# A change to a kernel

A Trainium2 kernel in Tile. Each change is traced through the code before it is run; then its result is given, and at the end why.

## The inputs

From the reference program:

~~~python
D_MODEL = 1024
BATCH = 1
SEQ = 256
DEPTH = 2
N_EVEN = (DEPTH + 1) // 2
N_ODD = DEPTH // 2
GLA_HEADS = 4
GLA_DK = 64
GLA_DV = 128
GLA_GATE_RANK = 16
GLA_GATE_TAU = 16.0
GLA_CHUNK = 64
DSA_HEADS = 4
DSA_HEAD_DIM = 128
IDX_HEADS = 8
IDX_DIM = 64
DSA_TOPK = 256
POOL_WINDOWS = (2, 4, 8, 16)
POOL_GROUPS = 4
POOL_CH = 128
SB_HEADS = 4
SB_HEAD_DIM = 128
BLOCK_Q = 128
ROPE_THETA = 10000.0
NORM_EPS = 1e-6
D_FF = ((8 * D_MODEL + 3 * 256 - 1) // (3 * 256)) * 256
AB_SPLITS = (GLA_HEADS * GLA_DK, GLA_HEADS * GLA_DK, GLA_HEADS * GLA_DV, GLA_GATE_RANK,
             GLA_HEADS * GLA_DV,
             DSA_HEADS * DSA_HEAD_DIM, DSA_HEADS * DSA_HEAD_DIM, DSA_HEADS * DSA_HEAD_DIM,
             IDX_HEADS * IDX_DIM, IDX_DIM, IDX_HEADS)
AB_IN = sum(AB_SPLITS)
D_MIX_AB = GLA_HEADS * GLA_DV + DSA_HEADS * DSA_HEAD_DIM
CD_SPLITS = (POOL_GROUPS * POOL_CH, SB_HEADS * SB_HEAD_DIM, SB_HEADS * SB_HEAD_DIM,
             SB_HEADS * SB_HEAD_DIM)
def setup_inputs(seed=0):
    out = dict(first_inputs(seed))
    for name, value in second_inputs(seed + 1).items():
        if name != "x":
            out[name + "_2"] = value
    return out
def setup_inputs(seed=0):
    import zlib
    import numpy as np
    out = dict(_drawn_inputs(seed))
    spreads = {}
    factors = {'gla_gate_b': 8.0,
     'dsa_q_norm': 5.413,
     'dsa_k_norm': 6.76,
     'sb_q_norm': 5.036,
     'sb_k_norm': 4.875,
     'lambda_q1_2': 6.035,
     'lambda_k1_2': 5.227,
     'lambda_q2_2': 2.91,
     'attn_subln_g_2': 4.968,
     'ffn_norm_g_2': 4.506,
     'final_norm_g_2': 2.716}
    for name, (base, spread) in spreads.items():
        noise = np.random.default_rng([zlib.crc32(name.encode()), seed]).standard_normal(out[name].shape)
        drawn = base * np.exp(spread * noise) if base else spread * noise
        out[name] = __import__('jax').numpy.asarray(drawn.astype(out[name].dtype))
    for name, factor in factors.items():
        out[name] = (out[name] * factor).astype(out[name].dtype)
    return out
~~~

## The kernel

This version passes the check below. Parts that the changes do not touch are left out, as marked.

~~~python
from contextlib import ExitStack
import numpy as np
import concourse.bass as bass
import concourse.tile as tile
from concourse import mybir
from concourse._compat import with_exitstack
F32 = mybir.dt.float32
F32R = mybir.dt.float32r
I32 = mybir.dt.int32
AF = mybir.ActivationFunctionType
ALU = mybir.AluOpType
AX = mybir.AxisListType
PSUM = bass.MemoryType.PSUM
P = 128
D = 1024
KD = 8
S = 256
DFF = 2816
KF = DFF // P
NEXP = 16
CAP = 34
NM = 16
L2 = S + NM
EPS = 1e-6
NEG = -1e30
TAKEN = -2e30
def _constants():
# ... lines 28 to 31 left out
    parts = {}
# ... lines 33 to 35 left out
    parts["ge"] = (i >= j)
    parts["ones"] = np.ones((P, P))
    parts["gb"] = (same & (i <= j)) / 16.0
    parts["gm"] = same * ((i <= j).astype(np.float64) - (i <= mid)) / 16.0
    parts["gl"] = (same & (i > j)) / 16.0
    parts["sel4"] = np.repeat(((r % 32) == 0)[:, None], P, axis=1)
    rot = np.zeros((P, P))
    for m in range(P):
        if m % 64 < 32:
            rot[m + 32, m] = -1.0
        else:
            rot[m - 32, m] = 1.0
    parts["rot"] = rot
    inv = (10000.0 ** (-(np.arange(64) / 64.0))).astype(np.float32)
    parts["invf"] = np.repeat(inv[None, :], P, axis=0)
    parts["iota1"] = np.repeat(np.arange(1, CAP + 1)[None, :], P, axis=0)
    offs, arrs = {}, []
    for which, names in enumerate((("ident", "lt", "ones", "rot", "iota1"),
                                   ("sel4", "ge", "gt", "gb", "gm", "gl", "invf"))):
        at = 0
        for n in names:
            offs[n] = (which, at, parts[n].shape[1])
            at += parts[n].shape[1]
        arrs.append(np.concatenate([np.asarray(parts[n], np.float32) for n in names], axis=1))
    inv2 = (10000.0 ** (-(np.arange(0, 64, 2) / 64.0))).astype(np.float32)
# ... lines 61 to 72 left out
        np.concatenate([band0, band1], axis=2).reshape(P, 4 * 384))
CONST, COFF, ROPE2, BAND = _constants()
VCOLS = {"c": (0, 8), "mn0": (8, 8), "fn0": (16, 8), "mn1": (24, 8), "fn1": (32, 8), "mn2": (40, 8),
         "pscale": (48, 4), "sbq": (52, 1), "sbk": (53, 1), "conv": (54, 12), "ab0": (66, 48), "ab1": (114, 48), "fn2": (162, 8)}
NVC = 170
ROWS = {"out_norm": (0, 128), "dq": (128, 128), "dk": (256, 128), "subln": (384, 128), "ffn2": (512, 1024),
        "final": (1536, 1024), "g00": (2560, 1024), "g10": (3584, 1024), "g01": (4608, 1024), "g11": (5632, 1024),
        "lam": (6656, 256)}
NROW = 6912
def _pack(v):
    a = {k: np.asarray(x) for k, x in v.items()}
    def cols(x):
        return x.reshape(-1, P).T
    def wchunks(w, n):
        k = w.shape[0] // P
        return w.reshape(k, P, w.shape[1] // n, n).transpose(2, 1, 0, 3)
# ... lines 89 to 91 left out
    vec = [cols(a["c"][0]), cols(a["mix_norm"][0]), cols(a["ffn_norm"][0]), cols(a["mix_norm"][1]),
           cols(a["ffn_norm"][1]), cols(a["mix_norm_g_2"][0]), cols(a["pool_scale"][0]), cols(a["sb_q_norm"][0]),
           cols(a["sb_k_norm"][0]), cols(a["conv_w_2"][0].reshape(-1)), cols(a["ada_b"][0]), cols(a["ada_b"][1]),
           cols(a["ffn_norm_g_2"][0])]
    out["vec"] = np.concatenate(vec, axis=1)
    rows = [a["gla_out_norm"][0], a["dsa_q_norm"][0], a["dsa_k_norm"][0], a["attn_subln_g_2"][0], a["ffn_norm_g_2"][0],
            a["final_norm_g_2"], a["ada_b"][0, 2048:3072], a["ada_b"][0, 5120:6144], a["ada_b"][1, 2048:3072],
            a["ada_b"][1, 5120:6144], a["lambda_q1_2"][0], a["lambda_k1_2"][0], a["lambda_q2_2"][0],
            a["lambda_k2_2"][0]]
    out["rows"] = np.concatenate([x.reshape(-1) for x in rows])
    out["ada"] = a["ada_w"].reshape(2, 2, 4, P, 6, 2, 512).transpose(0, 4, 5, 1, 3, 2, 6)
    w = a["ab_w_in"][0]
    out["abs"] = wchunks(np.concatenate([w[:, 3600:3664], w[:, 3664:3672], w[:, 1024:1040]], axis=1), 88)[0]
    order = [slice(3088, 3600), slice(1552, 2064), slice(2064, 2576), slice(2576, 3088), slice(0, 512),
             slice(512, 1024), slice(1040, 1552)]
    out["abw"] = np.stack([wchunks(w[:, s], 512)[0] for s in order])
    out["abo"] = wchunks(a["ab_w_out"][0], 1024)
# ... lines 109 to 128 left out
def tile_kernel(ctx: ExitStack, tc: tile.TileContext, A: dict, out: bass.AP, dbg=None):
    nc = tc.nc
    dbg = dbg or {}
    def dump(name, ap):
        if name in dbg:
            nc.gpsimd.dma_start(dbg[name], ap)
    def pool(name, bufs=1, **kw):
        return tc.tile_pool(name=name, bufs=bufs, reuse_waits="tile", **kw)
    con = ctx.enter_context(tc.tile_pool(name="con", bufs=1))
    small = ctx.enter_context(tc.tile_pool(name="small", bufs=4))
    xt = con.tile([P, 2, D], F32, name="xt")
    vec = con.tile([P, NVC], F32, name="vec")
    cst0 = con.tile([P, CONST[0].shape[1]], F32, name="cst0")
    csts = [cst0, None]
    nc.scalar.dma_start(vec, A["vec"])
    nc.scalar.dma_start(cst0, A["cst"])
    nc.scalar.dma_start(xt, A["x"])
    def C(n):
        which, o, w = COFF[n]
        return csts[which][:, o:o + w]
    def V(n):
        o, w = VCOLS[n]
        return vec[:, o:o + w]
    def row_src(n, parts=P):
        o, w = ROWS[n]
        ap = A["rows"]
        return bass.AP(tensor=ap.tensor, offset=ap.offset + o, ap=[[0, parts], [1, w]])
    def load_row(p, n, name, parts=P, **kw):
        t = p.tile([parts, ROWS[n][1]], F32, name=name, **kw)
        nc.scalar.dma_start(t, row_src(n, parts))
        return t
    ident = C("ident")
    mhalf = con.tile([P, 8], F32, name="mhalf")
    nc.gpsimd.memset(mhalf, -0.5)
    def rstd_of(ss, n, width, gain=None, parts=P):
        m = small.tile([P, 8], F32, name="rs_m")
        nc.vector.tensor_scalar(m[:parts, :n], ss, 1.0 / width, EPS, op0=ALU.mult, op1=ALU.add)
        r = small.tile([P, 8], F32, name="rs_r")
        nc.gpsimd.tensor_tensor(r[:parts, :n], m[:parts, :n], mhalf[:parts, :n], ALU.pow)
        if gain is not None:
            nc.vector.tensor_scalar(r[:parts, :n], r[:parts, :n], gain, None, op0=ALU.mult)
        return r[:parts, :n]
    def run_block1():
        with ExitStack() as b1:
            adap = b1.enter_context(pool("adap", 3))
            hp = b1.enter_context(pool("hp", 1))
            rawp = b1.enter_context(pool("rawp", 3))
            wsp = b1.enter_context(pool("wsp", 3))
            b1p = b1.enter_context(pool("b1p", 1))
            psm = b1.enter_context(pool("psm", 4, space=PSUM))
            pst = b1.enter_context(pool("pst", 2, space=PSUM))
            psa = b1.enter_context(pool("psa", 2, space=PSUM))
            csts[1] = b1p.tile([P, CONST[1].shape[1]], F32, name="cst1")
            nc.scalar.dma_start(csts[1], A["cst1"])
            def load_raw(src):
                t = rawp.tile([P, 4096], F32, name="raw")
                v = t[:, :src.shape[1] * src.shape[2]]
                nc.sync.dma_start(v.rearrange("p (a b) -> p a b", a=src.shape[1]), src)
                return v
            def split(raw):
                n = raw.shape[1]
                hi = wsp.tile([P, 1024], F32R, name="whi")
                lo = wsp.tile([P, 1024], F32R, name="wlo")
                nc.scalar.copy(hi[:, :n], raw)
                nc.vector.tensor_tensor(lo[:, :n], raw, hi[:, :n].bitcast(F32), ALU.subtract)
                return hi[:, :n], lo[:, :n]
            def mm3(ps, xh, xl, wh, wl, first, last):
                nc.tensor.matmul(ps, xh, wh, start=first, stop=False)
                nc.tensor.matmul(ps, xh, wl, start=False, stop=False)
                nc.tensor.matmul(ps, xl, wh, start=False, stop=last)
            TS = [slice(tt * P, (tt + 1) * P) for tt in range(2)]
            def linear(hh, hl, raw, width, evac):
                ps = [psm.tile([P, 512], F32, name="mm") for _ in range(2)]
                for pc in range(4):
                    wh, wl = split(raw[:, pc * 2 * width:(pc + 1) * 2 * width])
                    for tt in range(2):
                        for q in range(2):
                            k = pc * 2 + q
                            sl = slice(q * width, (q + 1) * width)
                            mm3(ps[tt][:, :width], hh[:, k, TS[tt]], hl[:, k, TS[tt]], wh[:, sl], wl[:, sl],
                                k == 0, k == KD - 1)
                for tt in range(2):
                    evac(tt, ps[tt])
            def linear_out(act, src, ks, g):
                ps = [[psm.tile([P, 512], F32, name="mm") for _ in range(2)] for _ in range(2)]
                todo = []
                def run(items, tt):
                    for k, wh, wl in items:
                        ah, al = act(k)
                        for n in range(2):
                            sl = slice(n * 512, (n + 1) * 512)
                            mm3(ps[tt][n], ah[:, TS[tt]], al[:, TS[tt]], wh[:, sl], wl[:, sl],
                                k == ks[0], k == ks[-1])
                for i, k in enumerate(ks):
                    if i % 4 == 0:
                        raw = load_raw(src[:, k:k + min(4, len(ks) - i)])
                    todo.append((k, *split(raw[:, (i % 4) * 1024:(i % 4 + 1) * 1024])))
                    if i < len(ks) - 3 or i == len(ks) - 1:
                        for tt in range(2):
                            run(todo, tt)
                        todo = []
                for tt in range(2):
                    for n in range(2):
                        sl = slice(n * 512, (n + 1) * 512)
                        y = b1p.tile([P, 512], F32, name="y_g")
                        nc.vector.tensor_tensor(y, ps[tt][n], g[:, sl], ALU.mult)
                        nc.vector.tensor_tensor(xt[:, tt, sl], xt[:, tt, sl], y, ALU.add)
            csil = b1p.tile([P, KD], F32, name="csil")
            nc.scalar.activation(csil, V("c"), AF.Silu)
            crep = b1p.tile([P, KD, 32], F32, name="crep")
            nc.vector.tensor_copy(crep, csil[:, :, None].to_broadcast([P, KD, 32]))
            mod = {}
            def ada(layer, part):
                is_gate = part in (2, 5)
                if is_gate:
                    g = mod[layer, part] = b1p.tile([P, D], F32, name=f"grow{layer}{part}", tag=f"grow{part}")
                    nc.scalar.dma_start(g, row_src(f"g{0 if part == 2 else 1}{layer}"))
                else:
                    t = mod[layer, part] = b1p.tile([P, KD], F32, name=f"mod{layer}{part}")
                    pc = pst.tile([P, 512], F32, name="tr")
                for half in range(2):
                    pa = psa.tile([P, 512], F32, name="ps_ada", tag="sa")
                    for rnd in range(2):
                        raw = adap.tile([P, 4, 512], F32, name="raw_a")
                        nc.sync.dma_start(raw, A["ada"][layer, part, half, rnd])
                        for grp in range(4):
                            nc.tensor.matmul(pa[grp * 32:(grp + 1) * 32, :], crep[:, rnd * 4 + grp, :], raw[:, grp],
                                             start=rnd == 0, stop=rnd == 1)
                    sa = b1p.tile([P, 512], F32, name="ada_sb")
                    nc.scalar.copy(sa, pa)
                    if is_gate:
                        pb = psa.tile([P, 512], F32, name="ps_adb", tag="sa")
                        nc.tensor.matmul(pb, C("sel4"), sa, start=True, stop=True)
                        nc.vector.tensor_tensor(g[:, half * 512:(half + 1) * 512], pb,
                                                g[:, half * 512:(half + 1) * 512], ALU.add)
                    else:
                        for q in range(4):
                            nc.tensor.matmul(pc[:, half * 4 + q:half * 4 + q + 1], sa[:, q * P:(q + 1) * P],
                                             C("sel4")[:, 0:1], start=True, stop=True)
                if not is_gate:
                    bias = V(f"ab{layer}")[:, part * 8:part * 8 + 8]
                    nc.vector.tensor_tensor(t, pc[:, :8], bias, ALU.add)
                    if part in (1, 4):
                        w = V(f"{'mn' if part == 1 else 'fn'}{layer}")
                        nc.vector.scalar_tensor_tensor(t, t, 1.0, w, op0=ALU.add, op1=ALU.mult)
            def norm_T(layer, which):
                a, b = mod[layer, 1 if which == 0 else 4], mod[layer, 0 if which == 0 else 3]
                hh = hp.tile([P, KD, S], F32R, name="hT_hi")
                hl = hp.tile([P, KD, S], F32R, name="hT_lo")
                with ExitStack() as nx:
                    np_ = nx.enter_context(pool("np", 2))
                    for tt in range(2):
                        xs = np_.tile([P, D], F32, name="xs")
                        ss = small.tile([P, 1], F32, name="nss")
                        nc.scalar.activation(xs, xt[:, tt], AF.Square, accum_out=ss)
                        r = rstd_of(ss, 1, D)
                        nc.vector.tensor_scalar(xs, xt[:, tt], r, None, op0=ALU.mult)
                        for k0 in (0, 4):
                            tr = pst.tile([P, 512], F32, name="tr")
                            for q in range(4):
                                nc.tensor.transpose(tr[:, q * P:(q + 1) * P], xs[:, (k0 + q) * P:(k0 + q + 1) * P], ident)
                            h = np_.tile([P, 4, P], F32, name="h_f")
                            for q in range(4):
                                k = k0 + q
                                nc.vector.tensor_scalar(h[:, q], tr[:, q * P:(q + 1) * P], a[:, k:k + 1], b[:, k:k + 1],
                                                        op0=ALU.mult, op1=ALU.add)
                            dst = hh[:, k0:k0 + 4, TS[tt]]
                            nc.scalar.copy(dst, h)
                            nc.vector.tensor_tensor(hl[:, k0:k0 + 4, TS[tt]], h, dst.bitcast(F32), ALU.subtract)
                return hh, hl
            def half_mix(tag):
                return [hp.tile([P, 4, S], F32R, name=f"mix_{tag}{n}", tag=f"{tag}_{n}") for n in ("hi", "lo")]
            def to_mixT(m, tt, src):
                mh, ml = m
                tr = pst.tile([P, 512], F32, name="tr")
                for q in range(4):
                    nc.tensor.transpose(tr[:, q * P:(q + 1) * P], src[:, q * P:(q + 1) * P], ident)
                tr3 = tr.rearrange("p (q t) -> p q t", q=4)
                dst = mh[:, :, TS[tt]]
                nc.scalar.copy(dst, tr3)
                nc.vector.tensor_tensor(ml[:, :, TS[tt]], tr3, dst.bitcast(F32), ALU.subtract)
            def ffn(layer, fill):
                hh, hl = norm_T(layer, 1)
                with ExitStack() as fx:
                    gp = fx.enter_context(pool("gp", 1))
                    gh = gp.tile([P, KF, S], F32R, name="gT_hi")
                    gl = gp.tile([P, KF, S], F32R, name="gT_lo")
                    for j in range(DFF // 256):
# ... lines 317 to 319 left out
                        ps = [psm.tile([P, 512], F32, name="mm") for _ in range(2)]
# ... lines 321 to 334 left out
                        for ft in range(2):
                            f = 2 * j + ft
                            sg = gp.tile([P, 256], F32, name="sg", bufs=2)
# ... lines 338 to 342 left out
            def head_rstd(ps):
                ss = small.tile([P, 4], F32, name="hss")
                jk = b1p.tile([P, P], F32, name="junk")
                for h in range(4):
                    nc.scalar.activation(jk, ps[:, h * P:(h + 1) * P], AF.Square, accum_out=ss[:, h:h + 1])
                return rstd_of(ss, 4, 128)
            def ab_mixer():
                with ExitStack() as mx:
                    mp = mx.enter_context(pool("mp", 1))
                    posi = mp.tile([P, 2], I32, name="posi")
                    nc.scalar.dma_start(posi, A["pos"])
                    posf = mp.tile([P, 2], F32, name="posf")
                    nc.vector.tensor_copy(posf, posi)
                    ang = mp.tile([P, 2, 64], F32, name="ang")
                    for tt in range(2):
                        nc.vector.tensor_scalar(ang[:, tt], C("invf"), posf[:, tt:tt + 1], None, op0=ALU.mult)
                    kk = mp.tile([P, 2, 64], F32, name="kk")
# ... lines 360 to 366 left out
                    sin = mp.tile([P, 2, 64], F32, name="sin")
                    cos = mp.tile([P, 2, 64], F32, name="cos")
# ... lines 369 to 373 left out
                    for n in ("dq", "dk"):
                        w = load_row(mp, n, f"w_{n}")
                        tcs = mp.tile([P, 2, 2, 64], F32, name=f"tc_{n}")
                        tsn = mp.tile([P, 2, 2, 64], F32, name=f"ts_{n}")
# ... lines 378 to 383 left out
                    ci = mp.tile([P, 2, 32], F32, name="ci")
                    si = mp.tile([P, 2, 2, 32], F32, name="si")
# ... lines 386 to 390 left out
                    bias = mp.tile([P, P], F32, name="cbias")
                    nc.vector.tensor_scalar(bias, C("ge"), -1.0, -NEG, op0=ALU.add, op1=ALU.mult)
                    raw = mp.tile([P, KD, 88], F32, name="raw_s", tag="vd")
# ... lines 394 to 398 left out
                    ikT = mp.tile([P, S], F32, name="ikT")
                    iw = mp.tile([P, 2, 8], F32, name="iw")
                    glT = mp.tile([32, S], F32, name="glT")
                    nc.gpsimd.memset(glT, 1.0)
                    def ev_small(tt, ps):
                        nc.vector.tensor_scalar(iw[:, tt], ps[:, 64:72], (8 ** -0.5) * (64 ** -0.5), None, op0=ALU.mult)
                        gl_ = tp.tile([P, 16], F32, name="gl_")
                        nc.vector.tensor_copy(gl_, ps[:, 72:88])
                        ik2 = tp.tile([P, 2, 2, 32], F32, name="ik2")
                        m2 = tp.tile([P, 2, 32], F32, name="ikm")
# ... lines 409 to 414 left out
                        tr = pst.tile([P, 512], F32, name="tr")
# ... lines 416 to 420 left out
                    def chunk(i):
                        return chunks[0] if i == 0 else load_raw(A["abw"][i])
                    def transpose_to(dst, src, eng):
                        tr = pst.tile([P, 512], F32, name="tr")
                        for q in range(4):
                            nc.tensor.transpose(tr[:, q * P:(q + 1) * P], src[:, q * P:(q + 1) * P], ident)
                        eng(dst, tr.rearrange("p (q t) -> p q t", q=4))
                    iqT = mp.tile([P, 4, S], F32, name="iqT")
                    qT = mp.tile([P, 4, S], F32, name="qT")
                    kT = mp.tile([P, 4, S], F32, name="kT")
                    rq = mp.tile([P, 2, 4], F32, name="rq")
                    def t5(n):
                        return tp.tile([P, 512], F32, name=n, tag="t5", bufs=5)
                    def ev_iq(tt, ps):
                        v = ps.rearrange("p (e h i) -> p e h i", e=8, h=2)
                        m1_, m2_ = t5("ro1"), t5("ro2")
                        m1 = m1_.rearrange("p (e h i) -> p e h i", e=8, h=2)
                        m2 = m2_.rearrange("p (e h i) -> p e h i", e=8, h=2)
                        nc.vector.tensor_tensor(m1, v, ci[:, tt, None, None, :].to_broadcast([P, 8, 2, 32]), ALU.mult)
                        for h in range(2):
                            nc.vector.tensor_tensor(m2[:, :, h], v[:, :, 1 - h],
                                                    si[:, tt, h, None, :].to_broadcast([P, 8, 32]), ALU.mult)
                        nc.gpsimd.tensor_tensor(m1_, m1_, m2_, ALU.add)
                        transpose_to(iqT[:, :, TS[tt]], m1_, nc.scalar.copy)
# ... lines 445 to 469 left out
                    def indexer(tt):
                        n = (tt + 1) * P
                        sc = tp.tile([P, n], F32, name=f"sc{tt}", bufs=1)
                        for hp_ in range(4):
                            pr = [psa.tile([P, 512], F32, name="ps_rel", tag="sa") for _ in range(2)]
# ... lines 475 to 477 left out
                            for s2 in range(2):
                                h = hp_ * 2 + s2
                                rl = tp.tile([P, S], F32, name="rl")
# ... lines 481 to 487 left out
                        m8 = tp.tile([P, 8], F32, name="m8")
# ... lines 489 to 499 left out
                    vd = mp.tile([P, 2, 512], F32, name="vd")
                    linear(hh, hl, chunk(3), 512, lambda tt, ps: nc.scalar.copy(vd[:, tt], ps))
                    m_dsa = half_mix("mA")
                    def dsa(tt):
                        n = (tt + 1) * P
                        po = psa.tile([P, 512], F32, name="ps_o", tag="sa")
                        mx_ = tp.tile([P, 4], F32, name="mx_")
                        sm_ = tp.tile([P, 4], F32, name="sm_")
                        for h in range(4):
                            pl = pst.tile([P, 512], F32, name="tr")
                            nc.tensor.matmul(pl[:, :n], qT[:, h, TS[tt]], kT[:, h, :n], start=True, stop=True)
                            lg = tp.tile([P, S], F32, name="lg")
# ... lines 512 to 516 left out
                            tr = pst.tile([P, 512], F32, name="tr")
                            for kt in range(tt + 1):
                                nc.tensor.transpose(tr[:, TS[kt]], lg[:, TS[kt]], ident)
                            pT = tp.tile([P, S], F32, name="pT")
# ... lines 521 to 524 left out
                        rc = tp.tile([P, 4], F32, name="rc_")
# ... lines 526 to 531 left out
                    gup = mp.tile([17, S], F32, name="gup", tag="ikT")
                    nc.scalar.dma_start(gup, A["gate"])
                    onorm = load_row(mp, "out_norm", "onorm")
                    ga = mp.tile([P, 2, S], F32, name="ga")
                    dec = mp.tile([P, 2, 4], F32, name="dec")
                    ee = mp.tile([P, 2, 2, S], F32, name="ee")
                    ee2 = mp.tile([P, 2, 2, S], F32, name="ee2")
                    e1, e2, e3, e4 = ee[:, 0], ee[:, 1], ee2[:, 0], ee2[:, 1]
                    pz = psa.tile([P, 512], F32, name="ps_z", tag="sa")
# ... lines 541 to 548 left out
                    pd = pst.tile([P, 512], F32, name="tr")
# ... lines 550 to 554 left out
                    for tt in range(2):
                        pb = psa.tile([P, 512], F32, name="ps_b", tag="sa")
                        nc.tensor.matmul(pb[:, :256], C("gb"), ga[:, tt], start=True, stop=True)
                        nc.tensor.matmul(pb[:, 256:], C("gm"), ga[:, tt], start=True, stop=True)
                        pl = psa.tile([P, 512], F32, name="ps_l", tag="sa")
                        nc.tensor.matmul(pl[:, :256], C("gl"), ga[:, tt], start=True, stop=True)
# ... lines 561 to 567 left out
                    qkaT = mp.tile([P, 2, 2, S], F32, name="qkaT", tag="iqT")
                    qaT, kaT = qkaT[:, 0], qkaT[:, 1]
                    qkd = mp.tile([P, 2, 2, S], F32, name="qkd", tag="vd")
                    qdT, kd = qkd[:, 0], qkd[:, 1]
                    def ev_gqk(tt, ps):
                        q_, k_ = ps[:, :256], ps[:, 256:]
                        three = tp.tile([P, 3, 256], F32, name="three", bufs=1)
                        nc.vector.scalar_tensor_tensor(three[:, 0], q_, 0.125, e1[:, tt], op0=ALU.mult, op1=ALU.mult)
                        nc.vector.tensor_tensor(three[:, 1], k_, e2[:, tt], ALU.mult)
                        nc.vector.scalar_tensor_tensor(three[:, 2], q_, 0.125, e4[:, tt], op0=ALU.mult, op1=ALU.mult)
                        nc.vector.tensor_tensor(kd[:, tt], k_, e3[:, tt], ALU.mult)
                        for i, dst in enumerate((qaT, kaT, qdT)):
                            tr = pst.tile([P, 512], F32, name="tr")
                            for pr_ in range(2):
                                nc.tensor.transpose(tr[:, pr_ * P:(pr_ + 1) * P], three[:, i, pr_ * P:(pr_ + 1) * P], ident)
                            nc.scalar.copy(dst[:, :, TS[tt]], tr[:, :256].rearrange("p (a t) -> p a t", a=2))
                    linear(hh, hl, chunk(4), 512, ev_gqk)
                    vg = mp.tile([P, 2, 512], F32, name="vg", tag="ee")
                    linear(hh, hl, chunk(5), 512, lambda tt, ps: nc.scalar.copy(vg[:, tt], ps))
                    st = [None] + [mp.tile([P, 2, 2, P], F32, name=f"st{i}", tag=t)
# ... lines 588 to 590 left out
                    for cn in range(3):
                        tt, b0 = cn // 2, (cn % 2) * 64
                        pk = psa.tile([P, 512], F32, name="ps_kv", tag="sa")
# ... lines 594 to 608 left out
                    for tt in range(2):
# ... lines 610 to 612 left out
                        for s2 in range(2):
                            hs = slice(s2 * 64, (s2 + 1) * 64)
                            pa = psa.tile([P, 512], F32, name="ps_at", tag="sa")
# ... lines 616 to 620 left out
                        po = psa.tile([P, 512], F32, name="ps_og", tag="sa")
# ... lines 622 to 641 left out
                    def ev_gr(tt, ps):
                        sg = t5("sgr")
                        nc.scalar.activation(sg, ps, AF.Silu)
                        nc.vector.tensor_tensor(sg, sg, ogs[tt], ALU.mult)
                        dump(f"ogla{tt}", sg)
                        to_mixT(m_gla, tt, sg)
# ... lines 648 to 650 left out
            def cd_mixer():
# ... lines 652 to 654 left out
                with ExitStack() as mx:
                    mp = mx.enter_context(pool("mp1", 1))
                    tp = mx.enter_context(pool("tp1", 2))
                    qT = mp.tile([P, 4, S], F32, name="qT1")
                    kT = mp.tile([P, 4, S], F32, name="kT1")
                    band = mp.tile([P, 4, 384], F32, name="band")
                    pw = mp.tile([P, 4, P], F32, name="poolw")
                    nc.scalar.dma_start(band.rearrange("p a b -> p (a b)"), A["band"])
                    nc.scalar.dma_start(pw, A["poolw"])
                    def chunk(i):
                        return load_raw(A["cdw"][i])
                    def ev(dst, col, extra):
                        def f(tt, ps):
                            r = head_rstd(ps)
                            if extra is not None:
                                r2 = tp.tile([P, 4], F32, name="r2_")
                                nc.vector.tensor_scalar(r2, r, extra, None, op0=ALU.mult)
                                r = r2
                            t = tp.tile([P, 512], F32, name="qks")
# ... lines 674 to 676 left out
                            tr = pst.tile([P, 512], F32, name="tr")
# ... lines 678 to 687 left out
                    def stick(h):
                        pz = psa.tile([P, 512], F32, name="ps_z1", tag="sa")
                        nc.tensor.matmul(pz[:, :256], kT[:, h, :P], qT[:, h, :], start=True, stop=True)
                        nc.tensor.matmul(pz[:, 256:384], kT[:, h, P:], qT[:, h, P:], start=True, stop=True)
                        l = tp.tile([P, 384], F32, name="l_")
# ... lines 693 to 695 left out
                        sp = tp.tile([P, 384], F32, name="sp_")
                        nc.vector.scalar_tensor_tensor(sp, pz[:, :384], 0.0, l, op0=ALU.max, op1=ALU.add)
                        zl = tp.tile([P, 384], F32, name="zl_")
# ... lines 699 to 701 left out
                        pf = psa.tile([P, 512], F32, name="ps_f1", tag="sa")
                        nc.tensor.matmul(pf[:, :256], C("gt"), sp[:, :256], start=True, stop=False)
                        nc.tensor.matmul(pf[:, 128:256], C("ones"), sp[:, 256:384], start=False, stop=True)
                        nc.tensor.matmul(pf[:, 256:384], C("gt"), sp[:, 256:384], start=True, stop=True)
                        nc.vector.tensor_tensor(zl, zl, pf[:, :384], ALU.subtract)
                        w = tp.tile([P, 384], F32, name=f"wT{h}", bufs=1)
# ... lines 708 to 713 left out
                    us = mp.tile([P, 2, 512], F32, name="us")
                    linear(hh, hl, chunk(3), 512, lambda tt, ps: nc.scalar.copy(us[:, tt], ps))
                    ada(1, 4)
                    vs = mp.tile([P, 2, 512], F32, name="vs")
                    linear(hh, hl, chunk(2), 512, lambda tt, ps: nc.scalar.copy(vs[:, tt], ps))
                    for g in range(4):
                        gs = slice(g * P, (g + 1) * P)
                        pp = psa.tile([P, 512], F32, name="ps_p", tag="sa")
                        nc.tensor.matmul(pp[:, :256], us[:, 0, gs], band[:, g, :256], start=True, stop=False)
                        nc.tensor.matmul(pp[:, 128:256], us[:, 1, gs], band[:, g, 256:], start=False, stop=True)
                        pd = tp.tile([P, 256], F32, name="pd_")
                        nc.scalar.copy(pd, pp[:, :256])
                        py = psa.tile([P, 512], F32, name="ps_py", tag="sa")
                        nc.tensor.matmul(py[:, :256], pw[:, g], pd, start=True, stop=True)
                        yy = tp.tile([P, 256], F32, name="yy_")
# ... lines 729 to 732 left out
                    for tt in range(2):
                        po = psa.tile([P, 512], F32, name="ps_o1", tag="sa")
# ... lines 735 to 739 left out
                        ob = tp.tile([P, 512], F32, name="ob_")
                        nc.scalar.copy(ob, po)
                        dump(f"osb{tt}", ob)
                        to_mixT(m_sb, tt, ob)
                return lambda k: [t[:, k % 4] for t in (m_pool if k < 4 else m_sb)]
            ada(0, 0)
            ada(0, 1)
            mix = ab_mixer()
            linear_out(mix, A["abo"][0], [4, 5, 6, 7, 0, 1, 2, 3], mod[0, 2])
            dump("xm0", xt)
            ffn(0, {0: [(0, 5)], 3: [(1, 0)], 6: [(1, 1)], 9: [(1, 2)]})
            dump("xf0", xt)
# ... lines 752 to 757 left out
    with ExitStack() as late:
        mtp = late.enter_context(pool("mtp", 1))
        m2 = mtp.tile([NM, D], F32, name="meta")
        nc.scalar.dma_start(m2, A["meta"])
        rawp = late.enter_context(pool("rawp2", 4))
        def load_raw(src):
            t = rawp.tile([P, 8192], F32, name="raw2")
            if len(src.shape) == 4:
                v = t.rearrange("p (a b c) -> p a b c", a=src.shape[1], b=src.shape[2])
            else:
                v = t.rearrange("p (a b) -> p a b", a=src.shape[1])
            nc.sync.dma_start(v, src)
            return t
        TOK = [(NM, P), (NM + P, P), (0, NM)]
        def res(i):
            return xt[:, i] if i < 2 else m2
        def run_mixer2():
            with ExitStack() as b2:
# ... lines 776 to 780 left out
                def split(raw):
                    hi = wsp.tile([P, 512], F32R, name="whi2")
                    lo = wsp.tile([P, 512], F32R, name="wlo2", bufs=2)
                    nc.scalar.copy(hi, raw)
                    nc.vector.tensor_tensor(lo, raw, hi.bitcast(F32), ALU.subtract)
                    return hi, lo
                hh = hp.tile([P, KD, L2], F32R, name="h2T_hi")
                hl = hp.tile([P, KD, L2], F32R, name="h2T_lo")
                with ExitStack() as nx:
                    np_ = nx.enter_context(pool("np2", 2))
                    for i in (2, 0, 1):
                        t0, n = TOK[i]
                        xs = np_.tile([P, D], F32, name="xs2")
                        ss = small.tile([P, 1], F32, name="nss")
# ... lines 795 to 797 left out
                        for k0 in (0, 4):
                            tr = pst.tile([P, 512], F32, name="tr2")
# ... lines 800 to 802 left out
                            h = np_.tile([P, 4, P], F32, name="h2_f")
# ... lines 804 to 812 left out
                rope = mp.tile([P, 2, L2], F32, name="rope")
                nc.scalar.dma_start(rope, A["rope2"])
                subln = load_row(mp, "subln", "subln")
                lam4 = tp.tile([1, 4, 64], F32, name="lam4", tag="ta", bufs=3)
                nc.scalar.dma_start(lam4.rearrange("p a b -> p (a b)"), row_src("lam", 1))
                lv = tp.tile([1, 2, 64], F32, name="lv", tag="ta", bufs=3)
                ls = mp.tile([1, 2], F32, name="ls")
# ... lines 820 to 823 left out
                nl = mp.tile([1, 1], F32, name="nl")
# ... lines 825 to 827 left out
                pl0 = psa.tile([P, 512], F32, name="ps_lam", tag="sa")
                nc.tensor.matmul(pl0[:, :1], C("ones")[:1, :], nl, start=True, stop=True)
                nlam = mp.tile([P, 1], F32, name="nlam")
                nc.vector.tensor_copy(nlam, pl0[:, :1])
                cur = {}
                def in_proj(i, evac):
# ... lines 834 to 836 left out
                    ps = [psm.tile([P, 512], F32, name="mm2") for _ in range(4)]
# ... lines 838 to 846 left out
                cx = mp.tile([P, 4, L2], F32, name="cx")
                in_proj(0, lambda b, ps: nc.scalar.copy(cx[:, b], ps))
                cb = mp.tile([P, 4, L2], F32, name="cb")
                in_proj(1, lambda b, ps: nc.scalar.copy(cb[:, b], ps))
                mch = mp.tile([P, 4, L2], F32R, name="mc_hi")
                mcl = mp.tile([P, 4, L2], F32R, name="mc_lo")
                mtm = mp.tile([P, KD, 32], F32, name="mt_meta")
                cw = V("conv").rearrange("p (j b) -> p j b", j=3)
                def ev_cc(b, ps):
                    u = tp.tile([P, L2 + 2], F32, name="cu", tag="ta", bufs=3)
# ... lines 857 to 859 left out
                    y = tp.tile([P, L2], F32, name="cy", tag="ta", bufs=3)
# ... lines 861 to 868 left out
                qT = mp.tile([P, 4, L2], F32, name="qT2", tag="cx")
                kT = mp.tile([P, 4, L2], F32, name="kT2", tag="cb")
                def ev_rope(dst):
                    def f(b, ps):
                        t = tp.tile([P, L2], F32, name="rp0", tag="ta", bufs=3)
                        nc.scalar.copy(t, ps)
                        pr = psa.tile([P, 512], F32, name="ps_rot", tag="sa")
                        nc.tensor.matmul(pr[:, :L2], C("rot"), t, start=True, stop=True)
                        m = tp.tile([P, L2], F32, name="rp1", tag="ta", bufs=3)
                        nc.vector.tensor_tensor(m, pr[:, :L2], rope[:, 1], ALU.mult)
                        nc.gpsimd.tensor_tensor(t, t, rope[:, 0], ALU.mult)
                        nc.vector.tensor_tensor(dst[:, b], t, m, ALU.add)
                    return f
                in_proj(3, ev_rope(qT))
                in_proj(4, ev_rope(kT))
                v2 = mp.tile([P, 3, 4, P], F32, name="v2")
                def ev_v(b, ps):
                    t = tp.tile([P, L2], F32, name="rp0", tag="ta", bufs=3)
                    nc.scalar.copy(t, ps)
                    tr = pst.tile([P, 512], F32, name="tr2")
                    for kt, n in enumerate((P, P, NM)):
                        nc.tensor.transpose(tr[:n, kt * P:(kt + 1) * P], t[:, kt * P:kt * P + n], ident)
                    nc.vector.tensor_copy(v2[:, :2, b], tr[:, :256].rearrange("p (a d) -> p a d", a=2))
                    nc.vector.tensor_copy(v2[:NM, 2, b], tr[:NM, 256:384])
                in_proj(5, ev_v)
                mah = hp.tile([P, 4, L2], F32R, name="ma_hi", tag="h2T_hi")
                mal = hp.tile([P, 4, L2], F32R, name="ma_lo", tag="h2T_lo")
                def softmax_pair(parts, h, cols):
                    ss2 = [psm.tile([P, 512], F32, name="mm2") for _ in range(2)]
                    mx_ = tp.tile([P, 2], F32, name="mx2")
                    sm_ = tp.tile([P, 2], F32, name="sm2")
                    e = [tp.tile([P, L2], F32, name=f"e2{j}", tag="ta" if j else "tb", bufs=3 if j else 2) for j in range(2)]
# ... lines 901 to 916 left out
                    tr = pst.tile([P, 512], F32, name="tr2")
                    for kt, w in enumerate((P, P, NM)):
                        nc.tensor.transpose(tr[:w, kt * P:(kt + 1) * P], e[0][:, kt * P:kt * P + w], ident)
                    aT = tp.tile([P, 3, P], F32, name="aT2")
# ... lines 921 to 923 left out
                def pv(po, n, aT, h, o0):
                    for kt, w in enumerate((P, P, NM)):
                        nc.tensor.matmul(po[:n, h * P:(h + 1) * P], aT[:w, kt, o0:o0 + n], v2[:w, kt, h], start=kt == 0,
                                         stop=kt == 2)
                for i in (2, 0, 1):
                    t0, n = TOK[i]
                    n = max(n, 32)
                    po = psa.tile([P, 512], F32, name="ps_o2", tag="sa")
# ... lines 932 to 938 left out
                    ss = small.tile([P, 4], F32, name="hss")
                    jk = tp.tile([P, P], F32, name="junk2", tag="tb", bufs=2)
# ... lines 941 to 943 left out
                    oa = tp.tile([P, 512], F32, name="oa2", bufs=1)
# ... lines 945 to 948 left out
                    tr = pst.tile([P, 512], F32, name="tr2")
# ... lines 950 to 959 left out
                ps = [[psm.tile([P, 512], F32, name="mm2") for _ in range(2)] for _ in range(2)]
                pm = psa.tile([P, 512], F32, name="ps_m2", tag="sa")
# ... lines 962 to 991 left out
        with ExitStack() as b3:
# ... lines 993 to 998 left out
            def p1(n):
                return psc.tile([P, 512], F32, name=n, tag="ps_c")
            wr = mp.tile([P, KD, NEXP], F32, name="wr")
# ... lines 1002 to 1004 left out
            hr = [mp.tile([P, D], F32, name=f"hr{i}") for i in range(2)] + [mp.tile([NM, D], F32, name="hr2")]
            xT = mp.tile([P, KD, L2], F32, name="xT", tag="big")
            r3 = mp.tile([P, 3], F32, name="r3")
            nc.gpsimd.memset(r3, 1.0)
            pl = pst.tile([P, 512], F32, name="tr4")
# ... lines 1010 to 1018 left out
            for i in (0, 1, 2):
                t0, n = TOK[i]
                ss = small.tile([P, 1], F32, name="nss")
# ... lines 1022 to 1026 left out
            af = mp.tile([P, 3, NEXP], F32, name="af")
            mx = mp.tile([P, 3], F32, name="mx3")
            def bc(t):
                return t[:, :, None].to_broadcast([P, 3, NEXP])
# ... lines 1031 to 1042 left out
            wk = mp.tile([NEXP, L2], F32, name="wk")
            nc.vector.tensor_copy(wk, pt[:NEXP, :L2])
            v8 = mp.tile([NEXP, 8], F32, name="v8")
# ... lines 1046 to 1055 left out
            sel = mp.tile([P, 3, NEXP], F32, name="sel")
            nc.vector.tensor_copy(sel, ptk[:, :3 * NEXP].rearrange("p (a b) -> p a b", a=3))
            pp = p1("ps_pos")[:, :3 * NEXP].rearrange("p (a b) -> p a b", a=3)
            nc.tensor.matmul(pp[:, 2], C("lt")[:NM, :], sel[:NM, 2], start=True, stop=True)
            nc.tensor.matmul(pp[:, 0], C("ones")[:NM, :], sel[:NM, 2], start=True, stop=False)
            nc.tensor.matmul(pp[:, 0], C("lt"), sel[:, 0], start=False, stop=True)
            nc.tensor.matmul(pp[:, 1], C("ones")[:NM, :], sel[:NM, 2], start=True, stop=False)
            nc.tensor.matmul(pp[:, 1], C("ones"), sel[:, 0], start=False, stop=False)
            nc.tensor.matmul(pp[:, 1], C("lt"), sel[:, 1], start=False, stop=True)
            pos = mp.tile([P, 3, NEXP], F32, name="pos")
# ... lines 1066 to 1069 left out
            oh = mp.tile([P, 3, NEXP, CAP], F32, name="oh")
            Sa = mp.tile([P, 2, NEXP, CAP], F32, name="Sa")
            GROUPS = {0: 2, 2: 4, 6: 4, 10: 4, 14: 2}
            gather = {}
            def gather_group(e0):
# ... lines 1075 to 1081 left out
                xg = ep.tile([P, KD, 4 * CAP], F32, name="xgT", bufs=2)
# ... lines 1083 to 1097 left out
            for e in range(NEXP):
                xg, c0 = gather[e]
                cs = slice(c0, c0 + CAP)
                pg = psg.tile([P, 4, 512], F32, name="ps_gu")
# ... lines 1102 to 1110 left out
                sT = ep.tile([P, S], F32, name="sT", bufs=2)
                pt = pst.tile([P, 512], F32, name="tr4")
# ... lines 1113 to 1116 left out
                hb = mp.tile([P, 2048], F32, name="hb", tag="big")
# ... lines 1118 to 1121 left out
                hT = ep.tile([P, 16, CAP], F32, name="hTe", bufs=2)
                for b in range(2):
                    pt = pst.tile([P, 512], F32, name="tr4")
# ... lines 1125 to 1131 left out
                pd = psd.tile([P, 512], F32, name="ps_dn")
# ... lines 1133 to 1140 left out
                ye = ep.tile([P, 512], F32, name="ye", bufs=2)
                for n_ in range(2):
                    nc.scalar.copy(ye[n_ * 64:n_ * 64 + CAP], pd[n_ * 64:n_ * 64 + CAP])
                for tt in range(2):
                    for n_ in range(2):
                        b0 = n_ * 64
                        pc = psc.tile([P, 512], F32, name="ps_c")
# ... lines 1148 to 1151 left out
            for tt in range(2):
                ss = small.tile([P, 1], F32, name="nss")
                yo = mp.tile([P, D], F32, name=f"yo{tt}", tag=f"hr{tt}")
# ... lines 1155 to 1158 left out
_OUTS = [((1, S, D), "float32")]
def kernel(**inputs):
# ... lines 1161 to 1164 left out
    for name, a in _pack(inputs).items():
        arrays[f"in_{name}_dram"] = a
        aps[name] = nc.dram_tensor(f"in_{name}_dram", a.shape, mybir.dt.from_np(a.dtype), kind="ExternalInput").ap()
    out = nc.dram_tensor("out_0_dram", _OUTS[0][0], F32, kind="ExternalOutput").ap()
# ... lines 1169 to 1173 left out
~~~

## The check

Each version is built for the chip and then run in the instruction-level simulator with its race detector on. The run must end, and the outputs must be finite and agree with the reference within bounds. A version can fail by a data race, a semaphore race, a deadlock, NaN or inf, wrong values, a read of memory that it has not written, or a refusal by the build. The simulator fills memory that was never written with NaN and refuses most reads of bytes that still belong to an earlier tile. Tile gives a tile its slot at its first write; tiles of one tag take their slots in the order in which the code first writes them, while other ready work may be reordered; a deadlock over slots is found when the kernel is built.

## Change 1, to the kernel above

~~~diff
--- before.py
+++ after.py
@@ -99,7 +99,8 @@
             a["ada_b"][1, 5120:6144], a["lambda_q1_2"][0], a["lambda_k1_2"][0], a["lambda_q2_2"][0],
             a["lambda_k2_2"][0]]
     out["rows"] = np.concatenate([x.reshape(-1) for x in rows])
-    out["ada"] = a["ada_w"].reshape(2, 2, 4, P, 6, 2, 512).transpose(0, 4, 5, 1, 3, 2, 6)
+    out["ada0"] = a["ada_w"][0, :, :2048].reshape(2, 4, P, 2, 2, 512).transpose(3, 4, 0, 2, 1, 5)
+    out["ada"] = a["ada_w"].reshape(2, 4, 2, P, 6, D).transpose(0, 4, 1, 3, 2, 5)
     w = a["ab_w_in"][0]
     out["abs"] = wchunks(np.concatenate([w[:, 3600:3664], w[:, 3664:3672], w[:, 1024:1040]], axis=1), 88)[0]
     order = [slice(3088, 3600), slice(1552, 2064), slice(2064, 2576), slice(2576, 3088), slice(0, 512),
@@ -140,9 +141,7 @@
     vec = con.tile([P, NVC], F32, name="vec")
     cst0 = con.tile([P, CONST[0].shape[1]], F32, name="cst0")
     csts = [cst0, None]
-    nc.scalar.dma_start(vec, A["vec"])
-    nc.scalar.dma_start(cst0, A["cst"])
-    nc.scalar.dma_start(xt, A["x"])
+    nc.sync.dma_start(vec, A["vec"])
     def C(n):
         which, o, w = COFF[n]
         return csts[which][:, o:o + w]
@@ -170,7 +169,7 @@
         return r[:parts, :n]
     def run_block1():
         with ExitStack() as b1:
-            adap = b1.enter_context(pool("adap", 3))
+            adap = b1.enter_context(pool("adap", 2))
             hp = b1.enter_context(pool("hp", 1))
             rawp = b1.enter_context(pool("rawp", 3))
             wsp = b1.enter_context(pool("wsp", 3))
@@ -179,7 +178,6 @@
             pst = b1.enter_context(pool("pst", 2, space=PSUM))
             psa = b1.enter_context(pool("psa", 2, space=PSUM))
             csts[1] = b1p.tile([P, CONST[1].shape[1]], F32, name="cst1")
-            nc.scalar.dma_start(csts[1], A["cst1"])
             def load_raw(src):
                 t = rawp.tile([P, 4096], F32, name="raw")
                 v = t[:, :src.shape[1] * src.shape[2]]
@@ -238,39 +236,57 @@
             crep = b1p.tile([P, KD, 32], F32, name="crep")
             nc.vector.tensor_copy(crep, csil[:, :, None].to_broadcast([P, KD, 32]))
             mod = {}
-            def ada(layer, part):
-                is_gate = part in (2, 5)
-                if is_gate:
-                    g = mod[layer, part] = b1p.tile([P, D], F32, name=f"grow{layer}{part}", tag=f"grow{part}")
-                    nc.scalar.dma_start(g, row_src(f"g{0 if part == 2 else 1}{layer}"))
-                else:
-                    t = mod[layer, part] = b1p.tile([P, KD], F32, name=f"mod{layer}{part}")
-                    pc = pst.tile([P, 512], F32, name="tr")
+            last_load = [None]
+            def load_a(src):
+                t = adap.tile([P, 2048], F32, name="raw_a")
+                last_load[0] = nc.sync.dma_start(t.rearrange("p (a b) -> p a b", a=src.shape[1]), src).ins
+                return t
+            def ada_cols(layer, part, pc):
+                t = mod[layer, part] = b1p.tile([P, KD], F32, name=f"mod{layer}{part}")
+                bias = V(f"ab{layer}")[:, part * 8:part * 8 + 8]
+                nc.vector.tensor_tensor(t, pc, bias, ALU.add)
+                if part in (1, 4):
+                    w = V(f"{'mn' if part == 1 else 'fn'}{layer}")
+                    nc.vector.scalar_tensor_tensor(t, t, 1.0, w, op0=ALU.add, op1=ALU.mult)
+            def ada_first(part):
+                pc = pst.tile([P, 512], F32, name="tr")
                 for half in range(2):
                     pa = psa.tile([P, 512], F32, name="ps_ada", tag="sa")
                     for rnd in range(2):
-                        raw = adap.tile([P, 4, 512], F32, name="raw_a")
-                        nc.sync.dma_start(raw, A["ada"][layer, part, half, rnd])
+                        raw = load_a(A["ada0"][part, half, rnd])
                         for grp in range(4):
-                            nc.tensor.matmul(pa[grp * 32:(grp + 1) * 32, :], crep[:, rnd * 4 + grp, :], raw[:, grp],
-                                             start=rnd == 0, stop=rnd == 1)
-                    sa = b1p.tile([P, 512], F32, name="ada_sb")
-                    nc.scalar.copy(sa, pa)
-                    if is_gate:
+                            nc.tensor.matmul(pa[grp * 32:(grp + 1) * 32, :], crep[:, rnd * 4 + grp, :],
+                                             raw[:, grp * 512:(grp + 1) * 512], start=rnd == 0, stop=rnd == 1)
+                    sa = b1p.tile([P, D], F32, name="ada_sb", tag="ada_acc")
+                    nc.scalar.copy(sa[:, :512], pa)
+                    for q in range(4):
+                        nc.tensor.matmul(pc[:, half * 4 + q:half * 4 + q + 1], sa[:, q * P:(q + 1) * P],
+                                         C("sel4")[:, 0:1], start=True, stop=True)
+                ada_cols(0, part, pc[:, :8])
+            def ada(layer, part):
+                acc = b1p.tile([P, D], F32, name="ada_acc")
+                for k in range(KD):
+                    if k % 2 == 0:
+                        raw = load_a(A["ada"][layer, part, k // 2])
+                    w = raw[:, (k % 2) * D:(k % 2 + 1) * D]
+                    if k == 0:
+                        nc.vector.tensor_scalar(acc, w, csil[:, 0:1], None, op0=ALU.mult)
+                    else:
+                        nc.vector.scalar_tensor_tensor(acc, w, csil[:, k:k + 1], acc, op0=ALU.mult, op1=ALU.add)
+                if part in (2, 5):
+                    g = mod[layer, part] = b1p.tile([P, D], F32, name=f"grow{layer}{part}", tag=f"grow{part}")
+                    with tc.issue_after(last_load[0]):
+                        nc.sync.dma_start(g, row_src(f"g{0 if part == 2 else 1}{layer}"))
+                    for half in range(2):
+                        hs = slice(half * 512, (half + 1) * 512)
                         pb = psa.tile([P, 512], F32, name="ps_adb", tag="sa")
-                        nc.tensor.matmul(pb, C("sel4"), sa, start=True, stop=True)
-                        nc.vector.tensor_tensor(g[:, half * 512:(half + 1) * 512], pb,
-                                                g[:, half * 512:(half + 1) * 512], ALU.add)
-                    else:
-                        for q in range(4):
-                            nc.tensor.matmul(pc[:, half * 4 + q:half * 4 + q + 1], sa[:, q * P:(q + 1) * P],
-                                             C("sel4")[:, 0:1], start=True, stop=True)
-                if not is_gate:
-                    bias = V(f"ab{layer}")[:, part * 8:part * 8 + 8]
-                    nc.vector.tensor_tensor(t, pc[:, :8], bias, ALU.add)
-                    if part in (1, 4):
-                        w = V(f"{'mn' if part == 1 else 'fn'}{layer}")
-                        nc.vector.scalar_tensor_tensor(t, t, 1.0, w, op0=ALU.add, op1=ALU.mult)
+                        nc.tensor.matmul(pb, C("ones"), acc[:, hs], start=True, stop=True)
+                        nc.vector.tensor_tensor(g[:, hs], pb, g[:, hs], ALU.add)
+                else:
+                    pc = pst.tile([P, 512], F32, name="tr")
+                    for q in range(8):
+                        nc.tensor.matmul(pc[:, q:q + 1], acc[:, q * P:(q + 1) * P], C("ones")[:, 0:1], start=True, stop=True)
+                    ada_cols(layer, part, pc[:, :8])
             def norm_T(layer, which):
                 a, b = mod[layer, 1 if which == 0 else 4], mod[layer, 0 if which == 0 else 3]
                 hh = hp.tile([P, KD, S], F32R, name="hT_hi")
@@ -742,8 +758,12 @@
                         dump(f"osb{tt}", ob)
                         to_mixT(m_sb, tt, ob)
                 return lambda k: [t[:, k % 4] for t in (m_pool if k < 4 else m_sb)]
-            ada(0, 0)
-            ada(0, 1)
+            ada_first(0)
+            with tc.issue_after(last_load[0]):
+                nc.sync.dma_start(csts[1], A["cst1"])
+                nc.sync.dma_start(xt, A["x"])
+                nc.sync.dma_start(cst0, A["cst"])
+            ada_first(1)
             mix = ab_mixer()
             linear_out(mix, A["abo"][0], [4, 5, 6, 7, 0, 1, 2, 3], mod[0, 2])
             dump("xm0", xt)
~~~

### Trace

1. Hunks in the diff's order.
 - `_pack`: adds `out["ada0"]` (layer 0, first 2048 columns) and re-lays `out["ada"]` as layer, part, pair, P, 2, D.
 - Prologue: the `vec` load moves to the sync queue. The loads of `cst0` and `xt` are removed here.
 - Pool `adap`: bufs 3 to 2.
 - `b1p`: the load of `csts[1]` is removed, while its `b1p.tile` call stays.
 - The ada functions: `load_a`, `ada_cols`, `ada_first` and a new `ada` that accumulates on VectorE. New tag `ada_acc`; PSUM tags `tr` and `sa` are still used.
 - Start of the run: `ada_first(0)`, then the three loads of `csts[1]`, `xt` and `cst0` under `issue_after`, then `ada_first(1)`.

2. Are the `ada0` indices right? `reshape(2, 4, P, 2, 2, 512)` splits rows as rnd, grp, p and columns as part, half, 512. `transpose(3, 4, 0, 2, 1, 5)` gives part, half, rnd, p, grp, 512. `A["ada0"][part, half, rnd]` is [128, 4, 512], and `load_a` rearranges its 2048 columns with a=4. For grp = 3, `raw[:, 1536:2048]` meets `crep[:, rnd * 4 + 3, :]`, which is row chunk rnd*4+3. These agree with the removed layout.

3. Are the `ada` indices right? Rows split as 4, 2, P: row = (pair*2 + j)*128 + p. The slice `[layer, part, k // 2]` is [128, 2, 1024]. For k = 0 the columns are 0:1024 of a fresh tile, for k = 3 columns 1024:2048 of the second tile, and for k = 7 columns 1024:2048 of the fourth. `csil[:, k]` holds c[k*128+p], since `cols` is `reshape(-1, P).T`. So acc[p, d] is the sum over k of the products, and a matmul with ones adds the 128 partitions. For a gate, `pb` gets that sum on every row. For the others, `acc[:, q*P:(q+1)*P]` as stationary and `ones[:, 0:1]` as moving give column q with output m on partition m, which is the layout of `V`. The arithmetic holds.

4. Are the new operands legal? `tensor_scalar` and `scalar_tensor_tensor` take SBUF tensors with a [128, 1] fp32 scalar, all from partition 0. `acc` is input and output at identical positions, with no shifted overlap. `pb` is 512 fp32, one bank. The eight `pc` matmuls write separate columns with `start=True`; the Trainium skill's PSUM page states that this flag clears the bits and not the data, so column 0 survives the start of column 7. No objection here.

5. Space: `adap` falls by one 8 KiB slot and the 2 KiB `ada_sb` becomes the 4 KiB `ada_acc`. The per-partition total falls by 6 KiB.

6. Can two slots of `raw_a` or the single `ada_acc` slot lock up? In `ada_first`, loads 1 and 2 fill both slots; load 3 needs the release of slot 1, which follows the four matmuls of rnd 0. Those need only `crep` and `pa`. `sa` of half 1 waits for the four column matmuls of half 0. In `ada`, `acc` is released after its matmuls, and the next acc comes later in code order. No cycle appears from the counts alone, provided that the column matmuls can run; that is step 8.

7. `vec` is loaded on the sync queue before `nc.scalar.activation(csil, V("c"), AF.Silu)` is traced, so that read has a writer. `xt` and `cst0` are loaded after `ada_first(0)`. Does anything read them earlier? `ada_first` names neither `ident` nor `ones`, and `mhalf` comes from a memset. The printed first use of `ident` is in `norm_T` or later, and `C("ones")` is used in `ada`, not in `ada_first`. Those two are in order.

8. Who writes `csts[1]` before its first read? The constant groups are `("ident", "lt", "ones", "rot", "iota1")` and `("sel4", "ge", "gt", "gb", "gm", "gl", "invf")`. `sel4` is therefore in group 1 at offset 0, and `C("sel4")` returns `csts[1][:, 0:128]`.
 The removed line `nc.scalar.dma_start(csts[1], A["cst1"])` was its write before any ada ran. The new write stands after the call: `ada_first(0)` first, then `nc.sync.dma_start(csts[1], A["cst1"])`.
 By hand: `ada_first(0)`, half 0, loads rnd 0 and 1, runs eight matmuls into `pa`, copies to `sa[:, :512]`. Then q = 0: `nc.tensor.matmul(pc[:, 0:1], sa[:, 0:128], C("sel4")[:, 0:1], ...)`. At this point of the trace `csts[1]` has had no write. The same holds for q = 1 to 3 and for half 1, where q = 3 writes column 7: eight reads in total.

9. Could the later DMA be placed before those matmuls by scheduling? Dependencies are tracked in traced order. The matmuls come first as readers and the DMA after as writer, so the relation is write-after-read: the DMA is held behind the matmuls, never ahead. Moreover `issue_after(last_load[0])` only places it behind the fourth weight load on the sync queue, and is no wait for the matmuls' benefit. So no schedule gives the matmuls the constants.
 No other printed line writes `csts[1]`; the tile is private to `b1p`, and between its creation and `ada_first(0)` only function definitions and `csil`/`crep` work stand.

10. What shows first? A tile gets its slot at its first write, and `cst1` has none when it is read. Either the read is refused as one of memory never written, or the bytes are the simulator's NaN fill. In the latter case `pc` is NaN, `mod[0, 0]` is NaN through `ada_cols`, and then the shift `b` in `norm_T` carries it to everything. A build that stops at a reader ahead of its tile's allocation is also conceivable; the Trainium skill does not say. The underlying event is the same in each case.

11. Remaining places. `ada_first(1)` runs after the load of `csts[1]` and reads it properly. In `ada`, the gate row `g` is now written by DMA after the accumulation and before the `ALU.add` that reads it. Reuse of `grow{part}` by layer 1 waits for layer 0's readers in `linear_out`, which are traced earlier for part 2; for part 5 the calls are left out. Left-out lines 752 to 757 cannot change step 8, since they come later.

12. Weighing: the layout and arithmetic of the new `ada` stand. The fault in step 8 is certain on every schedule and lies in the very first ada call: the `sel4` column is read before `cst1` has been loaded. The forecast is a failure by a read of memory that was never written, with NaN or a build refusal as the less likely forms.

Verdict before the run: it reads memory that it has not written, or goes out of bounds (chance of passing: 3 in 100).

### Result

The version read memory that it had not written, or went out of bounds.

~~~text
RuntimeError: Attempt to read data for sbuf tensor cst1_91 (id: 10) accessed memory that's uninitialized
~~~

## Trying a fix

Step 8 found this fault: `cst1_91` is the tile `csts[1]`, whose `sel4` columns `ada_first(0)` reads before the load. A repair must trace that load ahead of the call; `xt` and `cst0`, unread there, can stay behind the weight loads.

~~~diff
--- before.py
+++ after.py
@@ -759,7 +759,7 @@
                         to_mixT(m_sb, tt, ob)
                 return lambda k: [t[:, k % 4] for t in (m_pool if k < 4 else m_sb)]
+            nc.sync.dma_start(csts[1], A["cst1"])
             ada_first(0)
             with tc.issue_after(last_load[0]):
-                nc.sync.dma_start(csts[1], A["cst1"])
                 nc.sync.dma_start(xt, A["x"])
                 nc.sync.dma_start(cst0, A["cst"])
~~~

The load of `csts[1]` becomes the traced writer before all eight `sel4` matmuls, so each waits for it. No tile, slot or byte is added. `xt` and `cst0` are still loaded before `ab_mixer`. What remains is a second fault hidden by the first, in the new VectorE accumulation, the two-slot `adap` pool or a left-out line; the printed indices and slot counts show none. Chance of passing: 88 in 100.

The patched version passed the check.

The run confirms that a load of `csts[1]` traced ahead of `ada_first(0)` lets the whole check pass; the patched version was not run on a chip. This is a cure: the matmuls now have a writer to wait for. It gives up one part of the change, since this load no longer stands behind the first four weight loads on the sync queue. The try says that a repair must trace the whole load ahead of the call, which is too strict: the column matmuls in `ada_first(0)` read only the first of the `sel4` columns, so only the load of that column has to be traced, and only ahead of those matmuls. The new accumulation and the two-slot `adap` passed only together with the rest, so no run tested them alone.

## Why change 1 failed

The deciding rule, from the check, is that a plain matmul's read needs an earlier write of its bytes; in straight code like this, of the writes to a tile, Tile by itself makes a reader wait only for those traced before it. Before the change, the load at the head of `run_block1` preceded every `ada` call and protected these reads. A chip would be harmed, by the code: the matmuls would multiply by whatever SBUF held, and `mod[0, 0]` would be wrong. Not run.

The trace in hindsight. Step 8 decided it, and its eight reads recount as two halves of four. Step 9 rightly denied that scheduling or `issue_after` could rescue them.

Step 3 says that `csil` holds c where it holds the SiLU of c, which leaves its layout argument intact. The 6 KiB of step 5 recounts as 8 KiB less one 2 KiB growth.

The first result settles step 10's doubt: the build went through and the simulator refused the read, so neither a build stop nor NaN came first. A deadlock over slots is found at the build, so that build also bears out step 6. The result left open the values, those with part 5 in step 11 among them, which rested on left-out lines; the patched version's pass shows no wrong values there.

To carry over. When a change moves the load of a packed constant tile later, resolve each constant name to its tile through the packing table, and check that every use traced before the new load reads only bytes that an earlier traced write covers.
